# A change to a kernel

A Trainium2 kernel in raw Bass. Each change is traced through the code before it is run; then its result is given, and at the end why.

## The inputs

From the reference program:

~~~python
D_MODEL = 1024
BATCH = 1
SEQ = 256
DEPTH = 1
DEC_BATCH = 8
DEC_SEQ = 1
PAST_LEN = 2048
PAGE_SIZE = 128
A_GROUPS = ((128, 1), (512, 4), (2048, 16))
N_A_GROUPS = len(A_GROUPS)
A_HEADS = 8
A_HEAD_DIM = 64
A_ROT_DIM = A_HEAD_DIM // 4
A_BAND = 128
A_SCALE = A_HEAD_DIM ** -0.5
ROPE_THETA = 500000.0
R_HEADS = 4
R_QK_DIM = D_MODEL // R_HEADS
R_V_DIM = 2 * R_QK_DIM
R_CHUNK = 128
R_THETA = 10000.0
D_FF = ((8 * D_MODEL // 3 + 127) // 128) * 128
EPS = 1e-6
NEG = -1e30
A_QKV_W = N_A_GROUPS * A_HEADS * A_HEAD_DIM
R_QK_W = R_HEADS * R_QK_DIM
R_V_W = R_HEADS * R_V_DIM
SPLIT_SIZES = (A_QKV_W, A_QKV_W, A_QKV_W, R_QK_W, R_QK_W, R_V_W, R_V_W, D_MODEL, D_MODEL)
SPLIT_POINTS = tuple(sum(SPLIT_SIZES[:i + 1]) for i in range(len(SPLIT_SIZES) - 1))
D_IN = sum(SPLIT_SIZES)
kernel_name = 'hybrid_dilated_retention_macaron_step'
_drawn_inputs = setup_inputs
def setup_inputs(seed: int = 0) -> dict:
    key = jax.random.key(seed)
    ks = jax.random.split(key, 19)
    f32 = jnp.float32
    def nrm(k, shape, scale):
        return jax.random.normal(k, shape, f32) * scale
    def gain(k, n):
        return 1.0 + 0.05 * jax.random.normal(k, (DEPTH, n), f32)
    kv_tail = (2, A_HEADS, A_HEAD_DIM)
    return {
        'x_prompt': nrm(ks[0], (BATCH, SEQ, D_MODEL), 1.0),
        'x_sample': nrm(ks[1], (DEC_BATCH, DEC_SEQ, D_MODEL), 1.0),
        'cache_kv_a0': nrm(ks[2], (DEPTH, DEC_BATCH, min(A_GROUPS[0][0], PAST_LEN)) + kv_tail, 1.0),
        'cache_kv_a1': nrm(ks[3], (DEPTH, DEC_BATCH, min(A_GROUPS[1][0], PAST_LEN)) + kv_tail, 1.0),
        'cache_kv_a2': nrm(ks[4], (DEPTH, DEC_BATCH, min(A_GROUPS[2][0], PAST_LEN)) + kv_tail, 1.0),
        'state_ret': nrm(ks[5], (DEPTH, DEC_BATCH, R_HEADS, R_QK_DIM, R_V_DIM), 0.5),
        'ffn1_norm': gain(ks[6], D_MODEL),
        'ffn1_in': nrm(ks[7], (DEPTH, D_MODEL, 2 * D_FF), D_MODEL ** -0.5),
        'ffn1_out': nrm(ks[8], (DEPTH, D_FF, D_MODEL), D_FF ** -0.5),
        'mix_norm': gain(ks[9], D_MODEL),
        'w_in': nrm(ks[10], (DEPTH, D_MODEL, D_IN), D_MODEL ** -0.5),
        'a_q_norm': gain(ks[11], A_HEAD_DIM),
        'a_k_norm': gain(ks[12], A_HEAD_DIM),
        'w_pa': nrm(ks[13], (DEPTH, A_HEADS * A_HEAD_DIM, D_MODEL), (A_HEADS * A_HEAD_DIM) ** -0.5),
        'w_pb': nrm(ks[14], (DEPTH, R_V_W, D_MODEL), R_V_W ** -0.5),
        'w_o': nrm(ks[15], (DEPTH, D_MODEL, D_MODEL), D_MODEL ** -0.5),
        'ffn2_norm': gain(ks[16], D_MODEL),
        'ffn2_in': nrm(ks[17], (DEPTH, D_MODEL, 2 * D_FF), D_MODEL ** -0.5),
        'ffn2_out': nrm(ks[18], (DEPTH, D_FF, D_MODEL), D_FF ** -0.5),
    }
def setup_inputs(seed=0):
    import zlib
    import numpy as np
    out = dict(_drawn_inputs(seed))
    spreads = {}
    factors = {'a_q_norm': 8.0, 'ffn2_norm': 3.014}
    for name, (base, spread) in spreads.items():
        noise = np.random.default_rng([zlib.crc32(name.encode()), seed]).standard_normal(out[name].shape)
        drawn = base * np.exp(spread * noise) if base else spread * noise
        out[name] = jnp.asarray(drawn.astype(out[name].dtype))
    for name, factor in factors.items():
        out[name] = (out[name] * factor).astype(out[name].dtype)
    return out
~~~

## The kernel

This version passes the check below. Parts that the changes do not touch are left out, as marked.

~~~python
from contextlib import ExitStack
import numpy as np
import concourse.bass as bass
from concourse import mybir
F32 = mybir.dt.float32
F32R = mybir.dt.float32r
ALU = mybir.AluOpType
ACT = mybir.ActivationFunctionType
AX = mybir.AxisListType
P = 128
D = 1024
KD = D // P
S = 256
B = 8
T = S + B
PAST = 2048
DFF = ((8 * D // 3 + P - 1) // P) * P
FT = DFF // P
GROUPS = ((128, 1), (512, 4), (2048, 16))
G = len(GROUPS)
AH, AE = 8, 64
AW = AH * AE
AT = G * AW // P
RH, RQ, RV = 4, 256, 512
EPS = 1e-6
NEG = -1e30
SCALE = AE ** -0.5
# ... lines 28 to 36 left out
class Phase:
    def __init__(self, index):
        self.kind, self.quads, self.per_quad, self.owner = PHASES[index]
        self.q0 = sum(p[1] for p in PHASES[:index])
        self.out0 = sum(p[1] * p[2] for p in PHASES[:index] if p[3] == self.owner)
        self.previous = PHASES[index - 1][3] if index else self.owner
        self.previous_out = sum(p[1] * p[2] for p in PHASES[:index] if p[3] == self.previous)
# ... lines 44 to 49 stand in the diff
    return (0 if j % 2 == 0 else half_tiles(q, j - 1)) * P
TABLES = {}
_at = 0
for _name, _n in (("eps", 1), ("pad", 7), ("ones", P), ("cos_a", T), ("sin_a", T), ("cos_r", T), ("sin_r", T),
                  ("decay", RH * 2 * P), ("mask", G * 2 * P), ("ident", P), ("blocks", P), ("head", HEADW), ("sel", 2 * AT), ("seq", B * B), ("kdec", RH * 2), ("gamma", RH),
                  ("rsel", B), ("pick", B), ("own_head", AH), ("own_seq", B)):
# ... lines 56 to 67 left out
    half = AE // 8
# ... lines 69 to 87 left out
    mask = np.zeros((P, G, 2, P))
    qi, kj = np.arange(P)[:, None], np.arange(P)[None, :]
    for g, (_, dil) in enumerate(GROUPS):
# ... lines 91 to 111 left out
    row = np.arange(P)
# ... lines 113 to 118 left out
def trunk_step(nc, xT, tables, gains, w16, w11, cache0, cache1, cache2, state_in,
               yT, kT_out, v_out, ret_out, kv0_out, kv1_out, kv2_out, state_out):
    caches, kv_outs = (cache0, cache1, cache2), (kv0_out, kv1_out, kv2_out)
    with ExitStack() as ctx:
# ... lines 123 to 125 left out
            t = nc.alloc_sbuf_tensor_at(name, [P] + shape, dtype, offset=place["at"])
# ... lines 127 to 129 left out
        hh = fixed("hh", [KD, T], F32R)
        hl = fixed("hl", [KD, T], F32R)
# ... lines 132 to 149 left out
        def at(name, offset, shape, dtype=F32):
            return nc.alloc_sbuf_tensor_at(name, [P] + shape, dtype, offset=arena + offset)
        uh = at("uh", 0, [FT, T], F32R)
        ul = at("ul", 23232, [FT, T], F32R)
        silu = at("silu", 46464, [2, T])
        product = at("product", 48576, [2, T])
# ... lines 156 to 160 left out
        pair = at("pair", 58368, [2, 2, T])
# ... lines 162 to 172 left out
        qk = at("qk", 41472, [2 * AT, T])
        v_tok = at("v_tok", 66816, [2, G * AW])
# ... lines 175 to 187 left out
        obh = at("obh", 0, [RH * 4, T], F32R)
        dec_s = at("dec_s", 16896, [G, 64])
        dec_p = at("dec_p", 17664, [G * P + G])
        dec_pT = at("dec_pT", 19232, [G, 64])
        dec_own = at("dec_own", 20000, [G, 64])
# ... lines 193 to 205 stand in the diff
        oal = at("oal", 28800, [4, T], F32R)
        merge_a = at("merge_a", 91392, [2, T])
        merge = at("merge", 93504, [2, T])
        def const(name, rows=P):
            a, b = TABLES[name]
            return tab[0:rows, a:b]
        ident, ones, blocks, head = const("ident"), const("ones"), const("blocks"), const("head")
        eps = const("eps")
# ... lines 214 to 221 stand in the diff
            return ctx.enter_context(nc.semaphore(name))
# ... lines 223 to 228 left out
        out_of = {"act": sem("acc_out_act"), "dve": sem("acc_out_dve")}
        silu_done, u_split, u_hi = sem("silu_done"), sem("u_split"), sem("u_hi")
# ... lines 231 to 258 left out
        small_step = sem("small_step")
# ... lines 260 to 267 stand in the diff
        dec_pe, dec_dve, dec_act, dec_v_done, v_own_done = sem("dec_pe"), sem("dec_dve"), sem("dec_act"), sem("dec_v_done"), sem("v_own_done")
        att_scores, att_masked, att_negmax = sem("att_scores"), sem("att_masked"), sem("att_negmax")
        att_exp, att_prob = sem("att_exp"), sem("att_prob")
        att_turned, att_turned_out = sem("att_turned"), sem("att_turned_out")
        att_pv, att_out = sem("att_pv"), sem("att_out")
# ... lines 273 to 316 left out
        def three_passes(out, n, t, xh, xl, first, last):
            w_hi, w_lo = wh[n % HI_RING][:, t * P:(t + 1) * P], wl[n % RAW_RING][:, t * P:(t + 1) * P]
            nc.tensor.matmul(out, w_hi, xh, start=first, stop=False)
            nc.tensor.matmul(out, w_hi, xl, start=False, stop=False)
            return nc.tensor.matmul(out, w_lo, xh, start=False, stop=last)
        def pe_wait_half(pe, q, j):
            pe.wait_ge(lo_done, 4 * q + j + 1)
        def pe_wait_acc(pe, ph, local, keep):
            if local < keep and ph.q0 and ph.previous != ph.owner:
                behind = (2 if KIND_OF[ph.q0 - 1] == "fo" else keep) - 1 - local
                if behind >= 0:
                    pe.wait_ge(out_of[ph.previous], ph.previous_out - behind)
                return
            value = ph.out0 + local - keep + 1
            if value > 0:
                pe.wait_ge(out_of[ph.owner], value)
        def normed_tile(pe, r):
# ... lines 334 to 346 stand in the diff
            pe_wait_acc(pe, ph, m, 2)
            k = 0
            for j in range(4):
                pe_wait_half(pe, ph.q0 + m, j)
                pe.wait_ge(u_split, FT * r + k + FO_HALVES[j])
                for t in range(FO_HALVES[j]):
                    last = three_passes(acc[bank][:, 0:T], 4 * (ph.q0 + m) + j, t, uh[:, k], ul[:, k], k == 0, k == FT - 1)
                    k += 1
                last.then_inc(pe_half, 1)
# ... lines 356 to 396 left out
        def act_fi_quad(act, ph, qq):
            q = ph.q0 + qq
            r = 0 if ph.q0 < QUADS // 2 else 1
            for j in range(4):
                if j % 2 == 0:
                    i = FT * r + 2 * qq + j // 2
# ... lines 403 to 409 stand in the diff
            r = 0 if ph.q0 < QUADS // 2 else 1
            for j in range(4):
                if j % 2 == 1:
                    i = FT * r + 2 * qq + j // 2
                    dve.wait_ge(pe_half, 4 * q + j + 1)
# ... lines 415 to 421 stand in the diff
            r = 0 if ph.q0 < QUADS // 2 else 1
            for s in range(2):
                i = 2 * qq + s
                pool.wait_ge(out_of["dve"], ph.out0 + 2 * i + 2)
                u_h, u_l = uh[:, i], ul[:, i]
                nc.gpsimd.tensor_copy(u_h, product[:, s]).then_inc(u_hi, 1)
                pool.wait_ge(u_hi, FT * r + i + 1)
                nc.gpsimd.tensor_tensor(u_l, product[:, s], u_h.bitcast(F32), ALU.subtract).then_inc(u_split, 1)
        def act_fo_quad(act, ph, m, norm=None):
# ... lines 431 to 437 left out
        def dve_add_x(dve, ph, m, factor, bank):
            xm = x[:, m]
            nc.vector.scalar_tensor_tensor(xm, acc[bank][:, 0:T], factor, xm, ALU.mult,
                                           ALU.add).then_inc(out_of["dve"], 1)
        def dve_fo_quad(dve, ph, m, norm=None):
# ... lines 443 to 485 left out
        VKIND = {"vr": (vT_ret, 2, v_ret, vs_ret, vr_turned, vr_out, vrs_out),
# ... lines 487 to 761 left out
        def pe_samples_rows(pe, n):
# ... lines 763 to 765 left out
            for i in range(4):
                last = nc.tensor.transpose(bank6[0:B, i * P:(i + 1) * P], qk[:, 4 * n + i, S:T], ident)
            last.then_inc(qks_psum, 1)
        def act_samples_rows(act, n):
            act.wait_ge(qks_psum, n + 1)
            dst = (q_hl[0:B, :] if n < G else k_s)[:, (n % G) * AW:(n % G + 1) * AW]
            nc.scalar.activation(dst, bank6[0:B], ACT.Copy).then_inc(qks_out, 1)
        def dve_samples_low(dve, n):
            dve.wait_ge(qks_out, n + 1)
            cols = slice(n * AW, (n + 1) * AW)
# ... lines 776 to 874 stand in the diff
                pe.wait_ge((kq_mul[0], q_copied)[i % 2], i // 2)
            nc.tensor.matmul(aux67[:, i % 2], pick[:, b:b + 1].to_broadcast([P, P]), q_hl[:, g * AW:(g + 1) * AW], start=True, stop=True).then_inc(qb_psum, 1)
        def act_dec_q(act, i):
            act.wait_ge(qb_psum, i + 1)
            if i >= 2:
                act.wait_ge(kq_mul[1], i // 2)
            nc.scalar.activation(q_spread[:], aux67[:, 1], ACT.Copy).then_inc(q_copied, 1)
        def dec_mul(eng, ops, i):
            eng.wait_ge(kv_in[i % 4], 16 * (i // 4 + 1))
            if i % 2 == 0:
# ... lines 885 to 891 stand in the diff
            if i % 2 == 0:
# ... lines 893 to 899 stand in the diff
        def pe_dec_scores(pe):
            pe.wait_ge(dec_dve, 1)
            pe.wait_ge(kq_done, B * G)
            for g in range(G):
                nc.tensor.transpose(bank6[0:64, g * P:(g + 1) * P], dec_s[:, g], ident)
            for g in range(G):
                for r in range(2):
                    last = nc.tensor.matmul(bank6[32 * r:32 * r + 32, G * P + g:G * P + g + 1],
                                            qk_own[:, 4 * g:4 * g + 4].rearrange("p n b -> p (n b)"),
                                            blocks[:, r * AE:r * AE + 1], start=True, stop=True)
            last.then_inc(dec_pe, 1)
# ... lines 911 to 916 left out
        def act_dec_exp(act):
            act.wait_ge(dec_dve, 3)
            nc.scalar.activation(dec_p[0:64, :], bank6[0:64, 0:NK], ACT.Exp, bias=dec_m[0:64, 1:2], scale=SCALE,
                                 accum_out=dec_m[0:64, 2:3]).then_inc(dec_act, 1)
        def dve_dec_prob(dve):
            dve.wait_ge(dec_act, 1)
            nc.vector.reciprocal(dec_m[0:64, 3:4], dec_m[0:64, 2:3]).then_inc(dec_dve, 1)
            dve.wait_ge(dec_dve, 4)
            nc.vector.tensor_scalar(dec_p[0:64, :], dec_p[0:64, :], dec_m[0:64, 3:4], None,
                                    ALU.mult).then_inc(dec_dve, 1)
            dve.wait_ge(dec_dve, 5)
            for g in range(G):
                nc.vector.tensor_scalar(dec_diag[0:64, g], ident[0:64, 0:64], dec_p[0:64, G * P + g:G * P + g + 1],
                                        None, ALU.mult).then_inc(dec_dve, 1)
# ... lines 931 to 965 stand in the diff
        def pe_dec_gather(pe):
# ... lines 967 to 974 stand in the diff
        def dve_dec_out(dve):
            dve.wait_ge(dec_pe, 3)
# ... lines 977 to 983 stand in the diff
        SPREAD_AT = {18 + i: (2 * i, 2 * i + 1) for i in range(6)}
        SPREAD_AT.update({28 + i: tuple(range(AT + 3 * i, AT + 3 * i + 3)) for i in range(4)})
# ... lines 986 to 994 stand in the diff
            for n in range(2):
                half = slice(n * KD // 2, (n + 1) * KD // 2)
                sp.dma_start(x[:, half], xT[:, half]).then_inc(x_in[n], 16)
# ... lines 998 to 1043 left out
            for n in range(STATES):
# ... lines 1045 to 1049 left out
                ahead = n + 6 if n < 23 else n + 3
                if n >= 2 and ahead < STATES and (n < 23 or n >= 26):
# ... lines 1052 to 1062 stand in the diff
                if KIND_OF[q] in ("pb", "ga"):
                    sp.wait_ge(pe_half, 4 * q + 2)
# ... lines 1065 to 1083 left out
        def _(act):
# ... lines 1085 to 1186 left out
            for t in range(KD):
# ... lines 1188 to 1193 left out
                if t == 0:
                    act.wait_ge(small_pe, 1)
                    nc.scalar.activation(os_sum[:].rearrange("p h b -> p (h b)"), bank4[:, 0:RH * B], ACT.Sqrt,
                                         bias=eps, scale=1.0 / RV).then_inc(small_act, 1)
                if 2 <= t < 2 + RH:
# ... lines 1199 to 1233 stand in the diff
            for m in range(KD):
                nc.scalar.activation(gate_a[:, m], gate_a[:, m], ACT.Sigmoid).then_inc(gate_done, 1)
            for j in range(4):
                for m in (2 * j, 2 * j + 1):
                    act.wait_ge(merge_done, m + 1)
                    nc.scalar.activation(hh[:, m], merge[:, m % 2], ACT.Copy).then_inc(merge_hi, 1)
                act_ahead(act, p_pa.q0, j)
            for m in range(KD):
                act.wait_ge(out_of["dve"], p_wo.out0 + m + 1)
# ... lines 1243 to 1250 left out
        def _(dve):
# ... lines 1252 to 1327 left out
            for t in range(KD):
# ... lines 1329 to 1332 left out
                if t == 1:
                    dve.wait_ge(small_act, 2)
                    nc.vector.reciprocal(os_sum[:], os_sum[:]).then_inc(small_step, 1)
# ... lines 1336 to 1341 left out
                    nc.vector.tensor_tensor(ob[:, :, S:T], ob[:, :, S:T], o_s[:], ALU.mult).then_inc(small_step, 1)
# ... lines 1343 to 1375 stand in the diff
                    nc.vector.tensor_tensor(oal[:, n], oa[:, n], oah[:, n].bitcast(F32),
                                            ALU.subtract).then_inc(oa_split, 1)
            for j in range(4):
# ... lines 1379 to 1385 stand in the diff
                        dve.wait_ge(merge_lo[m % 2], m // 2)
                    nc.vector.tensor_tensor(merge[:, m % 2], merge_a[:, m % 2], gate_b[:, m],
                                            ALU.add).then_inc(merge_done, 1)
                dve.wait_ge(merge_hi, 2 * j + 2)
                nc.vector.tensor_tensor(hl[:, 2 * j + 1], merge[:, 1], hh[:, 2 * j + 1].bitcast(F32),
                                        ALU.subtract).then_inc(merge_lo[1], 1)
# ... lines 1392 to 1398 stand in the diff
                dve_ahead(dve, p_wo.q0 + m // 4, m % 4)
            ffn(fi2, fo2, None)
        @block.gpsimd
        def _(pool):
            def ffn(fi):
# ... lines 1404 to 1440 left out
        def _(pe):
# ... lines 1442 to 1532 left out
            for t in range(KD):
                if t == 0:
                    steps = {4: [small_sum], 5: [first_key], 6: [lambda: pe_dec_q(pe, 1)],
                             7: [lambda: pe_dec_q(pe, 2)]}
                else:
                    steps = {k: [lambda i=3 * t + n: pe_dec_q(pe, i)] for n, k in enumerate((2, 4, 7))}
                if t < V_LAST:
# ... lines 1540 to 1581 stand in the diff
                    pe_wait_acc(pe, p_pa, m, 4)
# ... lines 1583 to 1593 stand in the diff
                             {4: [lambda: k_rows(3 + m)]} if m < 3 else None)
# ... lines 1595 to 1610 left out
    at = np.cumsum([0, G * AW, G * AW, G * AW, RH * RQ, RH * RQ, RH * RV, RH * RV, D, D])
    qa, ka, va, qr, kr, vr, gr, ga, gb = (int(a) for a in at[:9])
# ... lines 1613 to 1616 left out
    pb = unit_array(i["w_pb"][0], [[(k, cols(m * P)) for k in range(16)] for m in range(KD)])
    pa = unit_array(i["w_pa"][0], [[(k, cols(m * P)) for m in range(n, n + 4) for k in range(4)] for n in (0, 4)])
# ... lines 1619 to 1633 left out
    caches = [i[f"cache_kv_a{g}"][0].reshape(B, -1, 2 * AW) for g in range(G)]
# ... lines 1635 to 1649 left out
    for g, (window, _) in enumerate(GROUPS):
# ... lines 1651 to 1654 left out
~~~

## The check

Each version is built for the chip and then run in the instruction-level simulator with its race detector on. The run must end, and the outputs must be finite and agree with the reference within bounds. A version can fail by a data race, a semaphore race, a deadlock, NaN or inf, wrong values, a read of memory that it has not written, or a refusal by the build. The simulator fills memory that was never written with NaN and refuses most reads of bytes that still belong to an earlier tile.

## Change 1, to the kernel above

~~~diff
--- before.py
+++ after.py
@@ -44,6 +44,12 @@
 QUADS = sum(p[1] for p in PHASES)
 KIND_OF = [p[0] for p in PHASES for _ in range(p[1])]
 SLOTS = 4 * QUADS
+def bank_of(ph, i):
+    if ph.kind in ("fo", "pb", "ga"):
+        return i % 2
+    if ph.kind in ("pa", "wo") or ph.kind == "fi" and ph.q0:
+        return (i + 2) % 4
+    return i % 4
 def half_tiles(q, j):
     return FO_HALVES[j] if KIND_OF[q] == "fo" else 8
 def half_offset(q, j):
@@ -193,13 +199,13 @@
         dec_diag = at("dec_diag", 20768, [G, 64])
         qk_own = at("qk_own", 21536, [AT, B])
         dec_m = at("dec_m", 21920, [4])
-        att_m = at("att_m", 21952, [2, 4])
+        att_m = at("att_m", 24032, [2, 4])
         q_spread = at("q_spread", 21984, [AW])
-        probT = at("probT", 16896, [6 * P])
+        probT = at("probT", 16896, [2, 6 * P])
         gate_b = at("gate_b", 99584, [KD, T])
         gate_a = at("gate_a", 0, [KD, T])
-        kv = at("kv", 91392, [4, AW])
-        v_own = at("v_own", 85248, [2, AW])
+        kv = [at(f"kv{i}", a, [AW]) for i, a in enumerate((91392, 93440, 95488, 97536, 85248, 87296, 89344, 108160))]
+        v_own = [at("v_own0", 21984, [AW]), at("v_own1", 91392, [AW])]
         prob = at("prob", 85248, [2, G, 2 * P])
         obl = at("obl", 24576, [RH * 4, T], F32R)
         oah = at("oah", 24576, [4, T], F32R)
@@ -214,8 +220,10 @@
         oa_at = TABLES["cos_r"][0]
         oa = tab[:, oa_at:oa_at + 4 * T].rearrange("p (n t) -> p n t", n=4)
         sel = nc.alloc_sbuf_tensor_at("sel", [P, AT * P], F32R, offset=tab_at + 4 * oa_at)
-        acc = [ctx.enter_context(nc.psum_tensor(f"acc{i}", [P, 512], F32)) for i in range(4)]
-        aux45 = ctx.enter_context(nc.psum_tensor("aux45", [P, 2, 512], F32))
+        acc = [ctx.enter_context(nc.psum_tensor(f"acc{i}", [P, 512], F32)) for i in range(2)]
+        att4 = ctx.enter_context(nc.psum_tensor("att4", [P, 4, 512], F32))
+        acc += [att4[:, 0], att4[:, 1]]
+        aux45 = att4[:, 2:4]
         aux67 = ctx.enter_context(nc.psum_tensor("aux67", [P, 2, 512], F32))
         bank4, bank5, bank6, bank7 = aux45[:, 0], aux45[:, 1], aux67[:, 0], aux67[:, 1]
         def sem(name):
@@ -260,8 +268,8 @@
         small_act = sem("small_act")
         small_pe = sem("small_pe")
         ob_hi, ob_split = sem("ob_hi"), sem("ob_split")
-        kv_in = [sem(f"kv_in{i}") for i in range(4)]
-        att_step = sem("att_step")
+        kv_in = [sem(f"kv_in{i}") for i in range(8)]
+        att_max, att_inv = sem("att_max"), sem("att_inv")
         qb_psum, kq_done = sem("qb_psum"), sem("kq_done")
         q_copied = sem("q_copied")
         kq_mul = [sem("kq_mul_dve"), sem("kq_mul_pool")]
@@ -334,13 +342,13 @@
             return lambda k: pe.wait_ge(normed_lo[k % 2], KD // 2 * r + k // 2 + 1)
         def pe_wide_half(pe, ph, qq, j, wait_x=None, between=None):
             pe_wait_half(pe, ph.q0 + qq, j)
-            pe_wait_acc(pe, ph, 4 * qq + j, 4)
+            pe_wait_acc(pe, ph, 4 * qq + j, 2 if ph.kind == "ga" else 4)
             for k in range(KD):
                 if wait_x is not None:
                     wait_x(k)
                 for step in (between or {}).get(k, ()):
                     step()
-                last = three_passes(acc[j][:, 0:T], 4 * (ph.q0 + qq) + j, k, hh[:, k], hl[:, k], k == 0, k == KD - 1)
+                last = three_passes(acc[bank_of(ph, j if ph.kind == "fi" else 4 * qq + j)][:, 0:T], 4 * (ph.q0 + qq) + j, k, hh[:, k], hl[:, k], k == 0, k == KD - 1)
             last.then_inc(pe_half, 1)
         def pe_fo_quad(pe, ph, m, bank):
             r = 0 if ph.q0 < QUADS // 2 else 1
@@ -403,7 +411,7 @@
                     act.wait_ge(pe_half, 4 * q + j + 1)
                     if i >= 2:
                         act.wait_ge(out_of["dve"], ph.out0 + 2 * (2 * qq + j // 2) - 2)
-                    nc.scalar.activation(silu[:, j // 2], acc[j][:, 0:T], ACT.Silu).then_inc(silu_done, 1)
+                    nc.scalar.activation(silu[:, j // 2], acc[bank_of(ph, j)][:, 0:T], ACT.Silu).then_inc(silu_done, 1)
                 act_ahead(act, q, j)
         def dve_fi_quad(dve, ph, qq):
             q = ph.q0 + qq
@@ -415,7 +423,7 @@
                     dve.wait_ge(silu_done, i + 1)
                     if i >= 2:
                         dve.wait_ge(u_split, i - 1)
-                    nc.vector.tensor_tensor(product[:, j // 2], silu[:, j // 2], acc[j][:, 0:T],
+                    nc.vector.tensor_tensor(product[:, j // 2], silu[:, j // 2], acc[bank_of(ph, j)][:, 0:T],
                                             ALU.mult).then_inc(out_of["dve"], 2)
                 dve_ahead(dve, q, j)
         def pool_fi_quad(pool, ph, qq):
@@ -776,99 +784,113 @@
             nc.vector.tensor_tensor(q_hl[32:PICK, cols], bank6[0:B], q_hl[0:B, cols].bitcast(F32),
                                     ALU.subtract).then_inc(qs_lo, 1)
         def pe_scores(pe, i):
-            h, qb = i // 2, i % 2
+            pair, qb = i // 2, i % 2
             if i:
-                pe.wait_ge(att_masked, i)
-            rows = slice((h % 2) * AE, (h % 2 + 1) * AE)
+                pe.wait_ge(att_masked, 2 * i)
+            else:
+                pe.wait_ge(out_of["act"], p_gb.out0 + KD)
             keys = (qb + 1) * P
-            for g in range(G):
-                t = g * 4 + h // 2
-                last = nc.tensor.matmul(aux45[:, g // 2, (g % 2) * S + (S - keys if qb == 0 else 0):
-                                              (g % 2) * S + S],
-                                        qk[rows, t, qb * P:(qb + 1) * P], qk[rows, AT + t, 0:keys],
-                                        start=True, stop=True)
+            for n in range(G):
+                for r in range(2):
+                    rows = slice(r * AE, (r + 1) * AE)
+                    t = 4 * n + pair
+                    c = (n % 2 + 1) * S
+                    last = nc.tensor.matmul(att4[:, 2 * r + n // 2, c - keys:c], qk[rows, t, qb * P:(qb + 1) * P],
+                                            qk[rows, AT + t, 0:keys], start=True, stop=True)
             last.then_inc(att_scores, 1)
         def att_view(t, qb):
             return t[:, :, P:2 * P] if qb == 0 else t
-        def dve_scores(dve, i):
-            qb, two = i % 2, i % 2
+        def dve_scores(dve, i, r):
+            qb, n = i % 2, 2 * i + r
             dve.wait_ge(att_scores, i + 1)
-            if i >= 2:
-                dve.wait_ge(att_turned, i - 1)
-            scores = aux45[:].rearrange("p c f -> p (c f)")[:, 0:G * S].rearrange("p (g k) -> p g k", g=G)
+            if i:
+                dve.wait_ge(att_turned, n - 1)
+            else:
+                dve.wait_ge(dec_v_done, 5)
+            scores = att4[:, 2 * r:2 * r + 2].rearrange("p c f -> p (c f)")[:, 0:G * S].rearrange(
+                "p (g k) -> p g k", g=G)
             mask = const("mask").rearrange("p (g k) -> p g k", g=G)
-            nc.vector.tensor_tensor(att_view(prob[:, two], qb), att_view(scores, qb), att_view(mask, qb),
-                                    ALU.add).then_inc(att_masked, 1)
-            dve.wait_ge(att_masked, i + 1)
-            nc.vector.tensor_reduce(att_m[:, two, 0:1], att_view(prob[:, two], qb), AX.XY, ALU.max).then_inc(att_step, 1)
-            dve.wait_ge(att_step, 2 * i + 1)
-            nc.vector.tensor_scalar(att_m[:, two, 1:2], att_m[:, two, 0:1], -SCALE, None,
+            nc.vector.tensor_tensor(att_view(prob[:, r], qb), att_view(scores, qb), att_view(mask, qb), ALU.add).then_inc(att_masked, 1)
+            dve.wait_ge(att_masked, n + 1)
+            nc.vector.tensor_reduce(att_m[:, r, 0:1], att_view(prob[:, r], qb), AX.XY, ALU.max).then_inc(att_max, 1)
+            dve.wait_ge(att_max, n + 1)
+            nc.vector.tensor_scalar(att_m[:, r, 1:2], att_m[:, r, 0:1], -SCALE, None,
                                     ALU.mult).then_inc(att_negmax, 1)
-        def act_exp(act, i):
-            act.wait_ge(att_negmax, i + 1)
-            view = att_view(prob[:, i % 2], i % 2)
-            nc.scalar.activation(view, view, ACT.Exp, bias=att_m[:, i % 2, 1:2], scale=SCALE,
-                                 accum_out=att_m[:, i % 2, 2:3]).then_inc(att_exp, 1)
-        def dve_sum_inverse(dve, i):
-            dve.wait_ge(att_exp, i + 1)
-            nc.vector.reciprocal(att_m[:, i % 2, 3:4], att_m[:, i % 2, 2:3]).then_inc(att_step, 1)
-        def act_prob(act, i):
-            act.wait_ge(att_step, 2 * i + 2)
-            view = att_view(prob[:, i % 2], i % 2)
-            nc.scalar.activation(view, view, ACT.Copy, scale=att_m[:, i % 2, 3:4]).then_inc(att_prob, 1)
+        def act_exp(act, i, r):
+            act.wait_ge(att_negmax, 2 * i + r + 1)
+            view = att_view(prob[:, r], i % 2)
+            nc.scalar.activation(view, view, ACT.Exp, bias=att_m[:, r, 1:2], scale=SCALE,
+                                 accum_out=att_m[:, r, 2:3]).then_inc(att_exp, 1)
+        def dve_sum_inverse(dve, i, r):
+            dve.wait_ge(att_exp, 2 * i + r + 1)
+            nc.vector.reciprocal(att_m[:, r, 3:4], att_m[:, r, 2:3]).then_inc(att_inv, 1)
+        def act_prob(act, i, r):
+            act.wait_ge(att_inv, 2 * i + r + 1)
+            view = att_view(prob[:, r], i % 2)
+            nc.scalar.activation(view, view, ACT.Copy, scale=att_m[:, r, 3:4]).then_inc(att_prob, 1)
         def att_blocks(i):
             return [(g, kb) for g in range(G) for kb in range(i % 2 + 1)]
-        def turned_copies(i):
-            return 3 * ((i + 1) // 2) + (i + 1) % 2
-        def pe_turn(pe, i):
-            pe.wait_ge(att_prob, i + 1)
-            if i:
+        def turned_copies(i, r):
+            return sum(1 + n % 2 for n in range(i)) * 2 + (1 + i % 2) * (r + 1)
+        def pe_turn(pe, i, r):
+            pe.wait_ge(att_prob, 2 * i + r + 1)
+            if i == 0 and r == 0:
+                pe.wait_ge(dec_dve, DEC_DVE)
+            elif r == 0:
                 pe.wait_ge(att_out, i)
+            else:
+                pe.wait_ge(att_turned_out, turned_copies(i, 0))
             for n, (g, kb) in enumerate(att_blocks(i)):
                 c = kb * P if i % 2 else P
                 last = nc.tensor.transpose(aux67[:, n // 4, (n % 4) * P:(n % 4 + 1) * P],
-                                           prob[:, i % 2, g, c:c + P], ident)
+                                           prob[:, r, g, c:c + P], ident)
             last.then_inc(att_turned, 1)
-        def turned_copy(eng, i, part):
+        def turned_copy(eng, i, r, part):
             n = len(att_blocks(i))
             a, b = (0, min(n, 4)) if part == 0 else (4, n)
             if a >= b:
                 return
-            eng.wait_ge(att_turned, i + 1)
+            eng.wait_ge(att_turned, 2 * i + r + 1)
             if i:
                 eng.wait_ge(att_pv, i)
             src = aux67[:].rearrange("p c f -> p (c f)")[:, a * P:b * P]
             if part == 0:
-                nc.scalar.activation(probT[:, a * P:b * P], src, ACT.Copy).then_inc(att_turned_out, 1)
+                nc.scalar.activation(probT[:, r, a * P:b * P], src, ACT.Copy).then_inc(att_turned_out, 1)
             else:
-                nc.vector.tensor_copy(probT[:, a * P:b * P], src).then_inc(att_turned_out, 1)
+                nc.vector.tensor_copy(probT[:, r, a * P:b * P], src).then_inc(att_turned_out, 1)
         def pe_pv(pe, i):
-            h, qb = i // 2, i % 2
-            pe.wait_ge(att_turned_out, turned_copies(i))
+            pair = i // 2
+            pe.wait_ge(att_turned_out, turned_copies(i, 1))
             blks = att_blocks(i)
-            out = bank7[(h % 2) * AE:(h % 2 + 1) * AE, 256:256 + P]
             for n, (g, kb) in enumerate(blks):
-                last = nc.tensor.matmul(out, v_tok[:, kb, g * AW + h * AE:g * AW + (h + 1) * AE],
-                                        probT[:, n * P:(n + 1) * P], start=n == 0, stop=n == len(blks) - 1)
+                for r in range(2):
+                    c = g * AW + (2 * pair + r) * AE
+                    last = nc.tensor.matmul(bank7[r * AE:(r + 1) * AE, 256:256 + P], v_tok[:, kb, c:c + AE],
+                                            probT[:, r, n * P:(n + 1) * P], start=n == 0, stop=n == len(blks) - 1)
             last.then_inc(att_pv, 1)
         def act_pv(act, i):
-            h, qb = i // 2, i % 2
+            pair, qb = i // 2, i % 2
             act.wait_ge(att_pv, i + 1)
-            rows = slice((h % 2) * AE, (h % 2 + 1) * AE)
-            nc.scalar.activation(oa[rows, h // 2, qb * P:(qb + 1) * P], bank7[rows, 256:256 + P],
-                                 ACT.Copy).then_inc(att_out, 1)
-        def sp_kv_load(sp, n, part):
-            i = n % (B * G)
-            b, g = i // G, i % G
+            nc.scalar.activation(oa[:, pair, qb * P:(qb + 1) * P], bank7[:, 256:256 + P], ACT.Copy).then_inc(att_out, 1)
+        def kv_rows(b, g, part):
+            return caches[g][b].rearrange("(p d) c -> p d c", d=GROUPS[g][1])[:, 0, part * AW:(part + 1) * AW]
+        def sp_key_load(sp, n):
             if n >= 4:
-                m = n - 4
-                if m < B * G:
-                    sp.wait_ge(kq_done, m + 1)
-                else:
-                    sp.wait_ge(dec_v_done, m - B * G + 1)
-            dil = GROUPS[g][1]
-            src = caches[g][b].rearrange("(p d) c -> p d c", d=dil)[:, 0, part * AW:(part + 1) * AW]
-            sp.dma_start(kv[:, n % 4], src).then_inc(kv_in[n % 4], 16)
+                sp.wait_ge(kq_done, n - 3)
+            sp.dma_start(kv[n % 4][:], kv_rows(n // G, n % G, 0)).then_inc(kv_in[n % 4], 16)
+        def value_at(n):
+            group, b4 = n // 4, n % 4
+            return 4 * ((group + 1) % 2) + b4, 16 * ((group // 2 + 1) + (B * G // 4 if group % 2 else 0))
+        def sp_value_load(sp, n):
+            group, b4 = n // 4, n % 4
+            if group == 0:
+                sp.wait_ge(qb_psum, B * G)
+            elif group == 1:
+                sp.wait_ge(kq_done, B * G - 4 + b4 + 1)
+            else:
+                sp.wait_ge(dec_v_done, group - 1)
+            at_, _ = value_at(n)
+            sp.dma_start(kv[at_][:], kv_rows(4 * (group // G) + b4, group % G, 1)).then_inc(kv_in[at_], 16)
         def pe_dec_q(pe, i):
             b, g = i // G, i % G
             if i >= 2:
@@ -885,7 +907,7 @@
                 eng.wait_ge(qb_psum, i + 1)
             else:
                 eng.wait_ge(q_copied, i // 2 + 1)
-            ops.tensor_tensor(kv[:, i % 4], kv[:, i % 4], aux67[:, 0] if i % 2 == 0 else q_spread[:],
+            ops.tensor_tensor(kv[i % 4][:], kv[i % 4][:], aux67[:, 0] if i % 2 == 0 else q_spread[:],
                               ALU.mult).then_inc(kq_mul[i % 2], 1)
         def dve_dec_k(dve, i):
             b, g = i // G, i % G
@@ -893,7 +915,7 @@
                 dec_mul(dve, nc.vector, i)
             dve.wait_ge(kq_mul[i % 2], i // 2 + 1)
             out = dec_s[:, g].rearrange("p (r n b) -> p n r b", r=2, b=B)[:, :, :, b]
-            nc.vector.tensor_reduce(out, kv[:, i % 4].rearrange("p (n r e) -> p n r e", r=2, e=AE), AX.X,
+            nc.vector.tensor_reduce(out, kv[i % 4][:].rearrange("p (n r e) -> p n r e", r=2, e=AE), AX.X,
                                     ALU.add).then_inc(kq_done, 1)
         def dve_dec_own(dve):
             nc.vector.tensor_tensor(qk_own[:], qk[:, 0:AT, S:T], qk[:, AT:2 * AT, S:T], ALU.mult).then_inc(dec_dve, 1)
@@ -931,35 +953,40 @@
         def pe_dec_turn(pe):
             pe.wait_ge(dec_dve, 5 + G)
             for g in range(G):
-                nc.tensor.transpose(bank5[:, g * 64:(g + 1) * 64], dec_p[0:64, g * P:(g + 1) * P], ident[0:64, 0:64])
-            nc.tensor.matmul(bank4[0:B, 0:G * 64], const("rsel", 64), dec_diag[0:64].rearrange("p g r -> p (g r)"),
+                nc.tensor.transpose(bank6[:, g * 64:(g + 1) * 64], dec_p[0:64, g * P:(g + 1) * P], ident[0:64, 0:64])
+            nc.tensor.matmul(bank6[0:B, G * 64:2 * G * 64], const("rsel", 64), dec_diag[0:64].rearrange("p g r -> p (g r)"),
                              start=True, stop=True).then_inc(dec_pe, 1)
         def act_dec_turn(act):
             act.wait_ge(dec_pe, 2)
             for g in range(G):
                 nc.scalar.activation(dec_pT[:, g].rearrange("p (c h b) -> p h c b", c=2, b=4),
-                                     bank5[:, g * 64:(g + 1) * 64].rearrange("p (h c b) -> p h c b", c=2, b=4),
+                                     bank6[:, g * 64:(g + 1) * 64].rearrange("p (h c b) -> p h c b", c=2, b=4),
                                      ACT.Copy).then_inc(dec_act, 1)
-            nc.scalar.activation(dec_own[0:B].rearrange("p g r -> p (g r)"), bank4[0:B, 0:G * 64],
+            nc.scalar.activation(dec_own[0:B].rearrange("p g r -> p (g r)"), bank6[0:B, G * 64:2 * G * 64],
                                  ACT.Copy).then_inc(dec_act, 1)
         def pe_dec_own(pe):
-            pe.wait_ge(dec_act, 2 + G)
+            pe.wait_ge(v_own_done, 1)
             for g in range(G):
                 for n in range(4):
-                    nc.tensor.matmul(bank5[:, n * 16:(n + 1) * 16].rearrange("p (r b) -> p r b", r=2),
+                    nc.tensor.matmul(bank6[:, n * 16:(n + 1) * 16].rearrange("p (r b) -> p r b", r=2),
                                      v_s[0:B, g * AW + n * P:g * AW + (n + 1) * P],
                                      dec_own[0:B, g].rearrange("p (r n b) -> p n r b", r=2, b=B)[:, n],
                                      start=g == 0 and n == 0, stop=False, skip_group_check=True)
-        def pe_dec_v(pe, i):
-            b, g = i // G, i % G
-            n0 = B * G + i
-            pe.wait_ge(kv_in[n0 % 4], 16 * (n0 // 4 + 1))
-            nc.tensor.matmul(aux67[32 * (b % 4):32 * (b % 4) + 32, b // 4],
-                             dec_pT[:, g, 32 * (b // 4):32 * (b // 4) + 32], kv[:, n0 % 4],
-                             start=g == 0, stop=g == G - 1).then_inc(dec_v_done, 1)
+        def pe_dec_v(pe, group):
+            half, g = group // G, group % G
+            if group == 0:
+                pe.wait_ge(dec_act, 2 + G)
+            for b4 in range(4):
+                at_, count = value_at(4 * group + b4)
+                pe.wait_ge(kv_in[at_], count)
+            for b4 in range(4):
+                at_, _ = value_at(4 * group + b4)
+                last = nc.tensor.matmul(aux67[32 * b4:32 * b4 + 32, half], dec_pT[:, g, 32 * half:32 * half + 32],
+                                        kv[at_][:], start=g == 0, stop=g == G - 1)
+            last.then_inc(dec_v_done, 1)
         def dve_dec_own_rows(dve, half):
-            dve.wait_ge(dec_v_done, B * G // 2 * (half + 1))
-            nc.vector.tensor_tensor(v_own[:, half].rearrange("p (h e) -> p h e", h=AH),
+            dve.wait_ge(dec_v_done, G * (half + 1))
+            nc.vector.tensor_tensor(v_own[half][:].rearrange("p (h e) -> p h e", h=AH),
                                     aux67[:, half].rearrange("p (h e) -> p h e", h=AH),
                                     const("own_head").unsqueeze(2).to_broadcast([P, AH, AE]),
                                     ALU.mult).then_inc(v_own_done, 1)
@@ -967,8 +994,8 @@
             pe.wait_ge(v_own_done, 2)
             for half in range(2):
                 for n in range(4):
-                    out = bank5[:, n * 16:(n + 1) * 16].rearrange("p (r b) -> p r b", r=2)[:, :, 4 * half:4 * half + 4]
-                    last = nc.tensor.matmul(out, v_own[:, half, n * P:(n + 1) * P],
+                    out = bank6[:, n * 16:(n + 1) * 16].rearrange("p (r b) -> p r b", r=2)[:, :, 4 * half:4 * half + 4]
+                    last = nc.tensor.matmul(out, v_own[half][:, n * P:(n + 1) * P],
                                             const("own_seq").rearrange("p (r b) -> p r b", r=2),
                                             start=False, stop=half == 1 and n == 3, skip_group_check=True)
             last.then_inc(dec_pe, 1)
@@ -977,7 +1004,7 @@
             for r in range(2):
                 rows = slice(r * AE, (r + 1) * AE)
                 nc.vector.tensor_copy(oa[rows, :, S:T],
-                                      bank5[rows, 0:64].rearrange("p (n r b) -> p n r b", r=2, b=B)[:, :, r]
+                                      bank6[rows, 0:64].rearrange("p (n r b) -> p n r b", r=2, b=B)[:, :, r]
                                       ).then_inc(dec_dve, 1)
         DEC_DVE = 5 + G + 2
         fi1, fo1, p_qr, p_kr, p_vr, p_gr, p_qk, p_v, p_gb, p_pb, p_ga, p_pa, p_wo, fi2, fo2 = phases
@@ -986,9 +1013,10 @@
         V_TURNED = {t: t - 4 for t in range(4, AT)}
         V_LAST = 4
         QS_TURNED = {9: (0,), 10: (1,), 11: (2,)}
-        DEC_V = {2: range(0, 4), 3: range(4, 9), 4: range(9, 14), 5: range(14, 19), 6: range(19, 24)}
-        ATT_AT = 7
-        OA_SPLIT = {0: (0,), 1: (1,), 4: (2,), 7: (3,)}
+        DEC_V = {2: (5,), 3: (2,), 4: (1, 6), 5: (3, 7)}
+        ATT_AT = 5
+        ATT = AH
+        OA_SPLIT = {0: (0,), 1: (1,), 3: (2,), 6: (3,)}
         block = ctx.enter_context(nc.Block())
         @block.sync
         def _(sp):
@@ -1052,11 +1080,13 @@
                     sp_state_load(sp, ahead)
             sp.wait_ge(qk_done, 2 * AT)
             sp.dma_start(kT_out, qk[:, AT:2 * AT]).then_inc(stored, 16)
-            for n in range(2 * B * G):
-                sp_kv_load(sp, n, n // (B * G))
+            for n in range(B * G):
+                sp_key_load(sp, n)
                 if n == B * G // 2:
                     sp.wait_ge(v_out_sem, AT)
                     sp.dma_start(v_out.rearrange("(c p) f -> p c f", c=2), v_tok[:]).then_inc(stored, 16)
+            for n in range(B * G):
+                sp_value_load(sp, n)
             for q in range(p_pb.q0 + 2, fi2.q0):
                 sp.wait_ge(pe_half, 4 * q)
                 roll_more(sp, 2)
@@ -1199,35 +1229,40 @@
                     split_ob(t - 2)
                 act.wait_ge(pe_half, 4 * p_gb.q0 + t + 1)
                 nc.scalar.activation(gate_b[:, t], acc[t % 4][:, 0:T], ACT.Sigmoid).then_inc(out_of["act"], 1)
-            def att(i):
-                if i >= 2:
-                    act_pv(act, i - 2)
-                if i % 2:
-                    turned_copy(act, i - 1, 0)
-                if i < 16:
-                    act_exp(act, i)
-                    act_prob(act, i)
-                if i >= 1 and i % 2 == 0:
-                    turned_copy(act, i - 1, 0)
-                if i == 16:
-                    act_pv(act, i - 1)
+            def att(u):
+                i, second = divmod(u - ATT_AT, 2)
+                if u < ATT_AT:
+                    return
+                if second:
+                    if i < ATT:
+                        act_exp(act, i, 1)
+                    if 1 <= i <= ATT:
+                        act_pv(act, i - 1)
+                    if i < ATT:
+                        act_prob(act, i, 0)
+                        act_prob(act, i, 1)
+                        turned_copy(act, i, 0, 0)
+                else:
+                    if 1 <= i <= ATT:
+                        turned_copy(act, i - 1, 1, 0)
+                    if i < ATT:
+                        act_exp(act, i, 0)
             def split_oa(n):
-                act.wait_ge(att_out, 4 * n + 4)
+                act.wait_ge(att_out, 2 * n + 2)
                 nc.scalar.activation(oah[:, n], oa[:, n], ACT.Copy).then_inc(oa_hi, 1)
             for i in range(16):
                 if i == 0:
                     act_dec_exp(act)
-                if i >= ATT_AT:
-                    att(i - ATT_AT)
+                att(i)
                 act_ahead(act, p_pb.q0 + i // 4, i % 4)
                 if i == 1:
                     act_dec_turn(act)
             act.wait_ge(dec_dve, DEC_DVE)
             for t in range(KD):
-                att(16 - ATT_AT + t)
+                att(16 + t)
                 act_ahead(act, p_ga.q0 + t // 4, t % 4)
                 act.wait_ge(pe_half, 4 * p_ga.q0 + t + 1)
-                nc.scalar.activation(gate_a[:, t], acc[t % 4][:, 0:T], ACT.Copy).then_inc(out_of["act"], 1)
+                nc.scalar.activation(gate_a[:, t], acc[bank_of(p_ga, t)][:, 0:T], ACT.Copy).then_inc(out_of["act"], 1)
                 for n in OA_SPLIT.get(t, ()):
                     split_oa(n)
             act.wait_ge(out_of["act"], p_ga.out0 + KD)
@@ -1343,33 +1378,40 @@
                 dve_ahead(dve, p_gb.q0 + t // 4, t % 4)
             def pb_tile(m):
                 dve.wait_ge(pe_half, 4 * p_pb.q0 + 2 * m + 2)
-                nc.vector.tensor_tensor(gate_b[:, m], gate_b[:, m], acc[m % 4][:, 0:T],
+                nc.vector.tensor_tensor(gate_b[:, m], gate_b[:, m], acc[bank_of(p_pb, m)][:, 0:T],
                                         ALU.mult).then_inc(out_of["dve"], 1)
-            def att(i):
-                if i < 16:
-                    dve_scores(dve, i)
-                if i < 16:
-                    dve_sum_inverse(dve, i)
-                if i >= 1:
-                    turned_copy(dve, i - 1, 1)
+            def att(u):
+                i, second = divmod(u - ATT_AT, 2)
+                if u < ATT_AT:
+                    return
+                if second:
+                    if i < ATT:
+                        dve_sum_inverse(dve, i, 0)
+                        dve_sum_inverse(dve, i, 1)
+                        turned_copy(dve, i, 0, 1)
+                else:
+                    if i < ATT:
+                        dve_scores(dve, i, 0)
+                    if 1 <= i <= ATT:
+                        turned_copy(dve, i - 1, 1, 1)
+                    if i < ATT:
+                        dve_scores(dve, i, 1)
             for i in range(16):
                 if i == 0:
                     dve_dec_max(dve)
                 if i == 1:
                     dve.wait_ge(out_of["act"], p_gb.out0 + KD)
                     dve_dec_prob(dve)
-                if i == 5:
-                    dve_dec_own_rows(dve, 0)
-                if i == ATT_AT:
-                    dve_dec_own_rows(dve, 1)
+                if i in (ATT_AT, ATT_AT + 1):
+                    dve_dec_own_rows(dve, i - ATT_AT)
+                if i == ATT_AT + 1:
                     dve_dec_out(dve)
-                if i >= ATT_AT:
-                    att(i - ATT_AT)
+                att(i)
                 if i % 2:
                     pb_tile(i // 2)
                 dve_ahead(dve, p_pb.q0 + i // 4, i % 4)
             for t in range(KD):
-                att(16 - ATT_AT + t)
+                att(16 + t)
                 dve_ahead(dve, p_ga.q0 + t // 4, t % 4)
                 for n in OA_SPLIT.get(t, ()):
                     dve.wait_ge(oa_hi, n + 1)
@@ -1379,7 +1421,7 @@
                 for m in (2 * j, 2 * j + 1):
                     dve.wait_ge(pe_half, 4 * p_pa.q0 + j + 1)
                     dve.wait_ge(gate_done, m + 1)
-                    nc.vector.tensor_tensor(merge_a[:, m % 2], gate_a[:, m], acc[m % 4][:, 0:T],
+                    nc.vector.tensor_tensor(merge_a[:, m % 2], gate_a[:, m], acc[bank_of(p_pa, m)][:, 0:T],
                                             ALU.mult).then_inc(out_of["dve"], 1)
                     dve.wait_ge(out_of["dve"], p_pa.out0 + m + 1)
                     if m >= 2:
@@ -1392,7 +1434,7 @@
                 dve_ahead(dve, p_pa.q0, j)
             for m in range(KD):
                 dve.wait_ge(pe_half, 4 * p_wo.q0 + m + 1)
-                dve_add_x(dve, p_wo, m, 1.0, m % 4)
+                dve_add_x(dve, p_wo, m, 1.0, bank_of(p_wo, m))
                 dve_sum_square(dve, 2, m)
                 if m == KD - 1:
                     dve_norm(dve, 2)
@@ -1540,42 +1582,46 @@
                     steps[1] = [lambda: pe_v_tile(pe, p_v, AT - V_LAST + t)]
                 pe_wide_half(pe, p_gb, t // 4, t % 4, between=steps)
             pe.wait_ge(ob_split, RH)
-            def att_steps(i):
+            def att_steps(u):
                 steps = {k: [] for k in range(KD)}
-                if i < 16:
-                    steps[0 if i else 5].append(lambda: pe_scores(pe, i))
-                if i >= 2:
-                    steps[2].append(lambda: pe_pv(pe, i - 2))
-                if i == 0:
-                    steps[2].append(lambda: pe_dec_gather(pe))
-                    steps[5].insert(0, lambda: pe.wait_ge(dec_dve, DEC_DVE))
-                if i >= 1:
-                    steps[5 if i % 2 else 7].append(lambda: pe_turn(pe, i - 1))
-                if i == 16:
-                    steps[7].append(lambda: pe_pv(pe, i - 1))
+                i, second = divmod(u - ATT_AT, 2)
+                if u == 0:
+                    steps[5].append(lambda: pe_dec_scores(pe))
+                if u == 1:
+                    steps[7].append(lambda: pe_dec_turn(pe))
+                if u == ATT_AT:
+                    steps[5].append(lambda: pe_dec_own(pe))
+                for n, k in enumerate(DEC_V.get(u, ())):
+                    steps[k].append(lambda n=n: pe_dec_v(pe, sum(len(DEC_V[w]) for w in DEC_V if w < u) + n))
+                if u == ATT_AT + 1:
+                    steps[5].append(lambda: pe_dec_gather(pe))
+                if u < ATT_AT:
+                    return steps
+                if second:
+                    if 1 <= i <= ATT:
+                        steps[0].append(lambda: pe_pv(pe, i - 1))
+                    if i < ATT:
+                        steps[7].append(lambda: pe_turn(pe, i, 0))
+                else:
+                    if i < ATT:
+                        steps[1].append(lambda: pe_scores(pe, i))
+                    if 1 <= i <= ATT:
+                        steps[4].append(lambda: pe_turn(pe, i - 1, 1))
                 return steps
             for i in range(16):
                 m = i // 2
                 pe_wait_half(pe, p_pb.q0 + i // 4, i % 4)
                 if i % 2 == 0:
-                    pe_wait_acc(pe, p_pb, m, 4)
-                steps = att_steps(i - ATT_AT) if i >= ATT_AT else {k: [] for k in range(KD)}
-                if i == 0:
-                    steps[5].append(lambda: pe_dec_scores(pe))
-                if i == 1:
-                    steps[7].append(lambda: pe_dec_turn(pe))
-                if i == 2:
-                    steps[3].append(lambda: pe_dec_own(pe))
-                for n, v in enumerate(DEC_V.get(i, ())):
-                    steps[4 + n if i == 2 else (1, 3, 4, 6, 7)[n]].append(lambda v=v: pe_dec_v(pe, v))
+                    pe_wait_acc(pe, p_pb, m, 2)
+                steps = att_steps(i)
                 for t in range(8):
                     for step in steps[t]:
                         step()
                     k = 8 * (i % 2) + t
-                    last = three_passes(acc[m % 4][:, 0:T], 4 * p_pb.q0 + i, t, obh[:, k], obl[:, k], k == 0, k == 15)
+                    last = three_passes(acc[bank_of(p_pb, m)][:, 0:T], 4 * p_pb.q0 + i, t, obh[:, k], obl[:, k], k == 0, k == 15)
                 last.then_inc(pe_half, 1)
             for t in range(KD):
-                pe_wide_half(pe, p_ga, t // 4, t % 4, between=att_steps(16 - ATT_AT + t))
+                pe_wide_half(pe, p_ga, t // 4, t % 4, between=att_steps(16 + t))
             for j in range(4):
                 pe_wait_half(pe, p_pa.q0, j)
                 for m in (2 * j, 2 * j + 1):
@@ -1583,11 +1629,11 @@
                     for k in range(4):
                         if m == 0:
                             pe.wait_ge(oa_split, k + 1)
-                        last = three_passes(acc[m % 4][:, 0:T], 4 * p_pa.q0 + j, 4 * (m % 2) + k, oah[:, k], oal[:, k],
+                        last = three_passes(acc[bank_of(p_pa, m)][:, 0:T], 4 * p_pa.q0 + j, 4 * (m % 2) + k, oah[:, k], oal[:, k],
                                             k == 0, k == 3)
                 last.then_inc(pe_half, 1)
             def k_rows(n):
-                pe.wait_ge(att_out, 16)
+                pe.wait_ge(att_out, ATT)
                 pe_samples_rows(pe, n)
             for m in range(KD):
                 pe_wide_half(pe, p_wo, m // 4, m % 4, (lambda k: pe.wait_ge(merge_lo[k % 2], k // 2 + 1)) if m == 0 else None,
~~~

### Trace

1. Hunks in order.
   - `bank_of`: fo/pb/ga use banks 0–1; pa, wo and the second fi use (i+2)%4; the rest i%4.
   - Arena: `att_m` to 24032, `probT` doubled, `kv` as eight 2048-byte tensors, `v_own` split to 21984 and 91392.
   - PSUM: `acc[2]`, `acc[3]` and `aux45` become slices of `att4`.
   - Semaphores: `kv_in` goes from 4 to 8; `att_step` splits into `att_max` and `att_inv`.
   - `pe_wide_half` and the fi readers use `bank_of`; ga keeps 2.
   - Attention works on two heads per unit (r = 0, 1), with 8 units.
   - Cache loads: keys through 4 buffers, values in groups of 4 through 8.
   - Decode turn, own and gather move to bank6; `pe_dec_v` goes by group.
   - `DEC_V`, `ATT_AT`, `OA_SPLIT` and the ACT, DVE and PE loops are rescheduled.

2. PSUM map. Allocation gives acc0, acc1, `att4` (four banks), `aux67` (two): 8 in all, as before. `acc[2]` and `acc[3]` are `att4[:, 0]` and `att4[:, 1]`, and bank4/bank5 are `att4[:, 2]` and `[:, 3]`. Score r=0 lies in banks 2–3, r=1 in 4–5, so the two row halves never share a bank. `c = (n % 2 + 1) * S` and `c - keys:c` give columns 128:256 for n=0, qb=0, which `att_view` reads.

3. Do pb tiles overtake gb in banks 0–1? For pb m=0, `behind` is 1, so 7 gb tiles are read; bank 0 was last gb tile 4. m=1 waits for 8. m=2 waits `out0+1`, tile 0 read. ga t=0 waits for 7 pb tiles (bank 0 was tile 6), t=1 for 8, t=2 for ga tile 0. Those counts match the two-bank rotation.

4. pa m=0 takes bank 2, last used by scores. PE ran `pe_turn(7,1)` after att_prob 16, which follows both masks. m=2 takes bank 0: `behind` 1, ga out 7, so tile 6 was read. m=3 waits for 8. wo m=0 waits for 5 pa outputs, and pa tile 4 was bank 2. fi2 j=0 waits for 5 wo outputs, tile 4, bank 2 again. fo2 m=0 takes bank 0, last used by fi2 j=2: its value is `out0 - 1`, but fi increments by 2, so the wait needs the last pair read. In pa, wo and fi2, PE and the engines that read the tiles index by `bank_of`.

5. Key and value loads. Keys load buffers 0–3 six times, `kv_in` 96. Value groups 1, 3, 5 expect 16·7=112, 128, 144; groups 0, 2, 4 on buffers 4–7 expect 16, 32, 48. Reuse: group 1 waits `kq_done` 21+b4, and key 20+b4 was that buffer's last. Group 2 waits dec_v_done 1 (group 0 read), group 5 waits 4 (group 3 read). One DMA per semaphore is in flight, which the Trainium skill's DMA page asks for. Row indices `4*(group//G)+b4` and `group%G` agree with the `dec_pT` slice and the quadrant 32·b4.

6. SBUF overlaps. kv4–6 cover 85248–91392, exactly `prob` (6144 bytes). DVE's first score waits dec_v_done 5, so groups 0–4 are read; group 5 uses kv0–3. `v_own1` is kv0's place, written after dec_v_done 6. `v_own0` is `q_spread`'s place; group 0 itself follows kq_done 24, so all products are finished. `probT` spans 16896–23040, over the decode buffers and half of `v_own0`; its first write follows att_turned 1, and `pe_turn(0,0)` waits `DEC_DVE`=10, after gather and `dve_dec_out`. `att_m` at 24032–24064 clears `probT`, `v_own0` and `obl` at 24576. kv7 at 108160 lies past `gate_b`'s end, 108032; other owners there, and the place of `v_s`, are in omitted lines.

7. Bank6 over time. Scores are read by dec_exp before `pe_dec_turn` (dec_dve 8). The turn fills columns 0:192 and 192:384, disjoint. ACT's reads bring dec_act to 1+3+1=5=2+G, and group 0 waits for that before overwriting bank6. `pe_dec_own` waits v_own_done 1, so half 0 was read. Does any start clear its bits before the gather? Between u=5 k=5 and u=6 k=5, PE writes group 5 in bank7 and pb in banks 0–1; scores(0) came at k=1. The single start at g=0, n=0 leaves later columns to overwrite, then g=1, 2 and the gather add. This agrees with the has_written rule on the Trainium skill's PSUM page.

8. Group order in `pe_dec_v`: u=2 gives 0, u=3 gives 1, u=4 gives 2 and 3, u=5 gives 4 and 5. Each quadrant starts at g=0 and stops at g=2; half 1 is wholly in bank7. Six groups, as the waits 3 and 6 expect.

9. Deadlock at the start of attention. PE u=5: scores(0), group 4, dec_own (needs DVE own_rows(0), whose dec_v_done 3 came at u=4), group 5. DVE then scores both heads and does pb tile 2. At u=6 PE gathers at k=5 (v_own_done 2 from DVE's start of i=6), DVE copies out, inverts; ACT exps (0,1), scales both; PE turns (0,0) at k=7. ACT's copy waits for that turn, and PE's half does not need that ACT iteration's later work beyond the ahead-conversion, whose depth is unseen; the old loop also had ACT wait on same-slot PE steps, though that alone proves nothing about depth. SP leaves the value loads after dec_v_done 4 at u=4, earlier than the old load that needed 20 of 24.

10. Middle trip, i=3 (u=11, 12). scores(3) waits att_masked 6, both masks of i=2. DVE (3,0) waits att_turned 5, turn(2,0); (3,1) waits 6, turn(2,1) at k=4 of the same slot. turn(2,1) waits turned_copies(2,0)=2+4+1=7, and copies of (2,1) cannot come early since they need that turn. At u=12 pv(2) waits 8, act_pv follows, turn(3,0) waits att_out 3, so bank7 is not rewritten while ACT reads it. Two engines raise att_turned_out, but each wait needs every copy issued so far.

11. `pe_pv` interleaves r=0 and r=1 in bank7 partitions 0–63 and 64–127, columns 256:384: different quadrants, so neither start clears the other's bits. `act_pv` reads all 128 rows into `oa[:, pair]`, matching heads 2·pair+r. ACT copies bank6 and DVE bank7 at the same time, without a shared bank.

12. Last trip: i=7 at u=19, 20; turn(7,1) at u=21; pv(7) at u=22, within 16+t. `OA_SPLIT` n=2 at t=3 needs att_out 6, met at u=18; n=3 at t=6 needs 8, met by act_pv(7) just before. `oah` overwrites `obl` only after ga's pe_half, so pb has read it. `k_rows` waits `ATT`=8.

13. Ranking: no printed line gives a fault. The riskiest new access is the value load into kv4–7 and the later write of `prob` over kv4–6; the latter closes at `dve.wait_ge(dec_v_done, 5)`, while the former leans on `sp.wait_ge(qb_psum, B * G)` and an unseen layout. A clean run is the likely result; a data race over a hidden tenant is the main residue.

Verdict before the run: it passes the check (chance of passing: 80 in 100).

### Result

The version passed the check. It also gave the right result on a Trainium2 chip.

## Why change 1 passed

A near version failed with a data race:

~~~text
PsumBankConflict: PSUM bank conflict (core 0): PE WRITE(att3) and the earlier PE WRITE(att3) both use PSUM bank 3, partitions 0-31, and nothing orders them: the earlier instruction is PE instruction #4505 and engine PE is only synchronized with PE instructions through #4451. PSUM collision: two Tensor Engine matmuls from different row tiles (stationary operands at SBUF partitions 0 and 64, tiling mode 64x128) write the same PSUM bank quadrant (partitions 0-127 and 0-127) without ordering. The PE array runs different row tiles of one tiling mode concurrently; on trn2 this is NRT error 1004 (PSUM_COLLISION) at 4 or more fp32 columns per matmul and silently wrong sums at 1-2 columns.
[cut]
~~~

From that version to this one (the hunks that bear on the fault; 9 others are left out):

~~~diff
--- before.py
+++ after.py
@@ -223,8 +221,8 @@
         oa = tab[:, oa_at:oa_at + 4 * T].rearrange("p (n t) -> p n t", n=4)
         sel = nc.alloc_sbuf_tensor_at("sel", [P, AT * P], F32R, offset=tab_at + 4 * oa_at)
-        acc = [ctx.enter_context(nc.psum_tensor(f"acc{i}", [P, 512], F32)) for i in range(3)]
-        att3 = ctx.enter_context(nc.psum_tensor("att3", [P, 3, 512], F32))
-        acc.append(att3[:, 0])
-        aux45 = att3[:, 1:3]
+        acc = [ctx.enter_context(nc.psum_tensor(f"acc{i}", [P, 512], F32)) for i in range(2)]
+        att4 = ctx.enter_context(nc.psum_tensor("att4", [P, 4, 512], F32))
+        acc += [att4[:, 0], att4[:, 1]]
+        aux45 = att4[:, 2:4]
         aux67 = ctx.enter_context(nc.psum_tensor("aux67", [P, 2, 512], F32))
         bank4, bank5, bank6, bank7 = aux45[:, 0], aux45[:, 1], aux67[:, 0], aux67[:, 1]
@@ -794,8 +792,9 @@
             keys = (qb + 1) * P
             for n in range(G):
-                for r, g in ((0, n), (1, (n + 2) % G)):
+                for r in range(2):
                     rows = slice(r * AE, (r + 1) * AE)
-                    t = 4 * g + pair
-                    last = nc.tensor.matmul(att3[:, g, (r + 1) * S - keys:(r + 1) * S], qk[rows, t, qb * P:(qb + 1) * P],
+                    t = 4 * n + pair
+                    c = (n % 2 + 1) * S
+                    last = nc.tensor.matmul(att4[:, 2 * r + n // 2, c - keys:c], qk[rows, t, qb * P:(qb + 1) * P],
                                             qk[rows, AT + t, 0:keys], start=True, stop=True)
             last.then_inc(att_scores, 1)
@@ -809,7 +808,8 @@
             else:
                 dve.wait_ge(dec_v_done, 5)
+            scores = att4[:, 2 * r:2 * r + 2].rearrange("p c f -> p (c f)")[:, 0:G * S].rearrange(
+                "p (g k) -> p g k", g=G)
             mask = const("mask").rearrange("p (g k) -> p g k", g=G)
-            nc.vector.tensor_tensor(att_view(prob[:, r], qb), att_view(att3[:, :, r * S:(r + 1) * S], qb),
-                                    att_view(mask, qb), ALU.add).then_inc(att_masked, 1)
+            nc.vector.tensor_tensor(att_view(prob[:, r], qb), att_view(scores, qb), att_view(mask, qb), ALU.add).then_inc(att_masked, 1)
             dve.wait_ge(att_masked, n + 1)
             nc.vector.tensor_reduce(att_m[:, r, 0:1], att_view(prob[:, r], qb), AX.XY, ALU.max).then_inc(att_max, 1)
~~~

`pe_scores` is where it could most easily have broken: it now issues both heads of a pair back to back. `rows = slice(r * AE, (r + 1) * AE)` puts r=0 at partition 0 and r=1 at partition 64, so these are two row tiles. The message states the rule: such tiles may run concurrently and must not write one bank quadrant unordered. The Trainium skill's PSUM page agrees and leaves the ordering to software.

Here `att4[:, 2 * r + n // 2, c - keys:c]` gives r=0 banks 2–3 and r=1 banks 4–5, so inside a unit the tiles never meet. Across units, `pe.wait_ge(att_masked, 2 * i)` orders them through DVE.

The near version indexed by group: `att3[:, g, ...]` with `((0, n), (1, (n + 2) % G))`. Three accumulators came first, so `att3[:, 0]` is bank 3. r=0 writes it at n=0 and r=1 at n=1, three matmuls later, with no wait between. That is likely the named pair. Different columns do not help, since the rule goes by bank and quadrant.

The kernel before the change computed one head per unit, so one row tile, and waited on `att_masked` between units.

The trace in hindsight. The forecast was right. Step 2 decided it: "so the two row halves never share a bank". It did not give the row-tile rule that makes this matter, and step 13 named the value loads as riskiest instead. Steps 6, 9 and 13 left doubts over hidden lines: the earlier tenants under kv4–kv7, the place of `v_s`, and the depth of `act_ahead`. The pass settles that the check finds no race or deadlock there; the chip run gave the right result, which shows no ordering by itself.

To carry over. When a change issues matmuls from different row tiles of one tiling mode (stationary operands at partitions 0 and 64) without a wait or an explicit drain between them, list the PSUM bank of each and check that no bank quadrant is shared, whatever the columns.
